# A change to a kernel

A Trainium2 kernel in raw Bass. Each change is traced through the code before it is run; then its result is given, and at the end why.

## The inputs

From the reference program:

~~~python
D_MODEL = 1024
BATCH = 1
SEQ = 1024
DEPTH = 1
CHUNK = 64
Q_BLOCK = 128
HEAD_DIM = 64
N_HEADS_FOX = 8
N_HEADS_DSA = 8
IDX_HEADS = 8
IDX_DIM = 64
TOPK_MAX = 256
ROPE_THETA = 10000.0
N_GROUPS = 4
EXPERTS_PER_GROUP = 8
N_EXPERTS = N_GROUPS * EXPERTS_PER_GROUP
TOP_K_INNER = 2
D_EXPERT = 512
EPS = 1e-6
W_FOX = N_HEADS_FOX * HEAD_DIM
W_DSA = N_HEADS_DSA * HEAD_DIM
IN_SPLITS = (W_FOX, W_FOX, W_FOX, N_HEADS_FOX,
             W_DSA, HEAD_DIM, HEAD_DIM,
             IDX_HEADS * IDX_DIM, IDX_DIM, IDX_HEADS,
             D_MODEL, D_MODEL)
IN_COLS = 3 * W_FOX + N_HEADS_FOX + W_DSA + 2 * HEAD_DIM + IDX_HEADS * IDX_DIM + IDX_DIM + IDX_HEADS + 2 * D_MODEL
POOL_WINDOWS = (2, 4, 8, 16)
POOL_GROUPS = len(POOL_WINDOWS)
POOL_WIDTH = D_MODEL // 2
POOL_GROUP_DIM = POOL_WIDTH // POOL_GROUPS
RNN_WIDTH = D_MODEL
RNN_HEADS = 16
RNN_HEAD_DIM = RNN_WIDTH // RNN_HEADS
RNN_CONV = 4
LRU_C = 8.0
D_FF = 3 * D_MODEL
FFN_CONV = 3
PLE_DIM = 256
N_BRANCH = 2
def setup_inputs(seed=0):
    out = dict(first_inputs(seed))
    for name, value in second_inputs(seed + 1).items():
        if name != "x":
            out[name + "_2"] = value
    return out
def setup_inputs(seed=0):
    import zlib
    import numpy as np
    out = dict(_drawn_inputs(seed))
    spreads = {}
    factors = {'norm1_g': 4.293,
     'b_gate': 8.0,
     'qn_fox': 8.0,
     'kn_fox': 8.0,
     'qn_dsa': 8.0,
     'kn_dsa': 8.0,
     'router_b_grp': 33.189,
     'router_b_exp': 30.842,
     'b_rg_gates_2': 21.748,
     'ffn_conv_b_2': 5.176,
     'g_ple_gate_2': 8.0,
     'g_ple_post_2': 3.818,
     'norm2_g': 3.838,
     'g_mix_pre_2': 2.877,
     'g_mix_post_2': 3.319,
     'pool_scale_2': 3.786,
     'g_ffn_post_2': 3.512}
    for name, (base, spread) in spreads.items():
        noise = np.random.default_rng([zlib.crc32(name.encode()), seed]).standard_normal(out[name].shape)
        drawn = base * np.exp(spread * noise) if base else spread * noise
        out[name] = __import__('jax').numpy.asarray(drawn.astype(out[name].dtype))
    for name, factor in factors.items():
        out[name] = (out[name] * factor).astype(out[name].dtype)
    return out
~~~

## The kernel

This version passes the check below. Parts that the changes do not touch are left out, as marked.

~~~python
from contextlib import ExitStack
import numpy as np
import concourse.bass as bass
from concourse import mybir
F32 = mybir.dt.float32
F32R = mybir.dt.float32r
BF16 = mybir.dt.bfloat16
I32 = mybir.dt.int32
ACT = mybir.ActivationFunctionType
ALU = mybir.AluOpType
AX = mybir.AxisListType
ds = bass.ds
P = 128
D = 1024
T = 1024
KD = D // P
NB = T // P
HALF = 512
# ... lines 19 to 26 left out
D_FF = 3072
# ... lines 28 to 39 left out
class Chain:
# ... lines 41 to 49 left out
    def enter(self, i, per):
        self.off, self.start, self.per = i * per, self.n, per
# ... lines 52 to 87 left out
def program(nc, A, out):
    alloc = nc.alloc_sbuf_tensor_at
    sems, suffix = {}, ""
    def S(name):
        if name not in sems:
            sems[name] = nc.alloc_semaphore(name=name + suffix)
        return sems[name]
# ... lines 95 to 104 left out
    o_bh, o_bl, o_c = o_b, o_b + 32768, o_b + 65536
    o_t = place(16384)
    wraw = alloc("wraw", [P, 2, KD, P], F32, offset=o_raw)
# ... lines 108 to 113 left out
    C = alloc("C", [P, KD, T], F32, offset=o_c)
    TT = alloc("TT", [P, 4, T], F32, offset=o_t)
    def small(name, shape, dt=F32):
        n = int(np.prod(shape[1:])) * (2 if dt == BF16 else 4)
        return alloc(name, shape, dt, offset=place((n + 31) // 32 * 32))
# ... lines 119 to 138 left out
    def vecd(name, j):
        return VEC[:, ds(j + VCOL[name], 1)]
# ... lines 141 to 239 left out
    pwh = alloc("pwh", [P, 4, P], F32R, offset=o_bh + 22528)
    pwl = alloc("pwl", [P, 4, P], F32R, offset=o_bh + 24576)
    Bl2 = alloc("Bl2", [P, 4, T], F32R, offset=o_bl + 16384)
    Cl = alloc("Cl", [P, KD, T], F32R, offset=o_c)
# ... lines 244 to 250 stand in the diff
    T4h = alloc("T4h", [P, 4, HALF], F32R, offset=o_bh + 16384)
# ... lines 252 to 260 stand in the diff
    upl = alloc("upl", [P, 2, KD, P], F32R, offset=o_bl + 8192)
    hidh = [alloc(f"hidh{i}", [P, T], F32R, offset=o_c + 24576 + 4096 * i) for i in range(2)]
    PR = alloc("PR", [P, NB, 256], F32, offset=o_bh)
# ... lines 264 to 269 left out
    acc = [nc.alloc_psum_tensor(f"acc{i}", [P, T], F32) for i in range(2)]
    XX = nc.alloc_psum_tensor("XX", [P, T], F32)
    X = [XX[:, i * HALF:(i + 1) * HALF] for i in range(2)]
    Y = nc.alloc_psum_tensor("Y", [P, T], F32)
# ... lines 274 to 283 left out
    hidTh = dram("hidTh", [D_FF, T])
    hidTl = dram("hidTl", [D_FF, T])
# ... lines 286 to 298 left out
    WUP = A["w_up_2"][0].rearrange("(k p) n -> p k n", p=P)
# ... lines 300 to 321 left out
    def product_run(pe, n0, n, ih, il, k=KD, k0=0):
        with pe.Fori(0, n // 2) as i:
# ... lines 324 to 327 left out
    def load(sp, n, r, src, k=KD, m=P, first=False, part=0):
        if not first:
            sp.wait_ge(w_lo, n - 1)
        sp.dma_start(wraw[:, r, 0:k, part:part + m], src).then_inc(w_land[r], 16)
    def load_run(sp, n0, n, src_of, k=KD):
        with sp.Fori(0, n // 2) as i:
            for r in range(2):
                load(sp, n0 + 2 * i + r, r, src_of(2 * i + r), k)
    def split(pool, n, r, land, k=KD, m=P, first=False, hi=whi, lo=wlo):
        ch = chain(pool, "pool")
# ... lines 338 to 340 left out
        ch(pool.tensor_tensor(hi[:, r, 0:k, 0:m], wraw[:, r, 0:k, 0:m], one[:, 0:1].unsqueeze(2).broadcast_to([P, k, m]),
                              ALU.mult))
        pool.tensor_tensor(lo[:, r, 0:k, 0:m], wraw[:, r, 0:k, 0:m], hi[:, r, 0:k, 0:m].bitcast(F32),
                           ALU.subtract).then_inc(w_lo, 1)
    def split_run(pool, n0, n, k=KD):
        ch = chain(pool, "pool")
        with pool.Fori(0, n // 2) as i:
            ch.enter(i, 2)
# ... lines 349 to 351 left out
    def product(pe, n, r, ih, il, k=KD, k0=0, m=P, free=None, ready=None, after=None, hi=whi, lo=wlo, arrived=None):
        hr = r if hi is whi else 0
        pe.wait_ge(w_lo, n + 1)
        if free is not None:
            pe.wait_ge(acc_free[r], free)
        for j in range(k):
            if arrived is not None and j % 2 == 0:
                pe.wait_ge(S(f"hid_in{arrived % 2}_{j // 2}"), 64 * (arrived // 2 + 1))
            if ready is not None:
                pe.wait_ge(ready[0], ready[1] + j + 1)
# ... lines 362 to 367 left out
            if after is not None and j < k - 1:
                after(j)
        last.then_inc(w_used, 1)
        if after is not None:
# ... lines 372 to 374 left out
    def ada_rows(dve, ch, total, rows, k, to=None, first=0):
        if k == first:
            ch(dve.tensor_scalar(total, rows, cact[:, 1, k:k + 1], None, ALU.mult))
        else:
            ch(dve.scalar_tensor_tensor(total if to is None else to, rows, cact[:, 1, k:k + 1], total, ALU.mult, ALU.add))
# ... lines 380 to 387 left out
        ch = chain(pool, "pool")
# ... lines 389 to 396 left out
        ch(pool.affine_select(out=causb[:], in_=causb[:], compare_op=ALU.is_ge, fill=NEG, base=0,
                              pattern=[[-1, P]], channel_multiplier=1))
        ch(pool.affine_select(out=strict[:], in_=strict[:], compare_op=ALU.is_gt, fill=0.0, base=0,
                              pattern=[[1, P]], channel_multiplier=-1))
# ... lines 401 to 427 left out
    def _(pe):
# ... lines 429 to 434 left out
        for m in range(KD):
            free = take(m % 2)
            if free is not None:
# ... lines 438 to 452 left out
        shift = [acc[1][:, 0:1]] + [XX[:, HALF * (m > 2) + m:HALF * (m > 2) + m + 1] for m in range(1, KD)]
# ... lines 454 to 456 left out
        for m in range(KD):
# ... lines 458 to 463 left out
            if m == 0:
                for h in range(2):
                    pe.matmul(XX[:, h * HALF:h * HALF + KD], ident[:], bs[:, 9, :], start=True, stop=False)
    @block.scalar
    def _(act):
        ch = chain(act, "act")
# ... lines 470 to 489 left out
    def _(dve):
        ch = chain(dve, "dve")
# ... lines 492 to 496 left out
        def rows(q, k):
            dve.wait_ge(S(f"ada_land{k}" if q else f"m_land{k}"), 16)
            end = k == SUMMED[q][-1]
            ada_rows(dve, ch, XX[:], adaraw[q][:, k, :], k, TT[:, 2 + q, :] if end else None, SUMMED[q][0])
# ... lines 501 to 555 left out
        ch = chain(act, "act")
        act.wait_ge(S(mean_done[0]), mean_done[1])
        ch(act.activation(r, Y[:], ACT.Ln, bias=eps[:]))
        ch(act.activation(r, r, ACT.Exp, scale=-0.5))
        act.sem_inc(S(tag + "_root"), 1)
    def newton_step(dve, ch, tag, r, t, to=None):
# ... lines 562 to 564 left out
        ch(dve.scalar_tensor_tensor(r if to is None else to, t, 1.5, r, ALU.add, ALU.mult))
    def tokens(h):
        return slice(h * HALF, (h + 1) * HALF)
    def product_half(pe, r, h, ih, il, done, ready=None, after=None, hi=whi, lo=wlo):
        for j in range(KD):
            if ready is not None:
                pe.wait_ge(ready[0], ready[1] + j + 1)
            o = acc[r][:, tokens(h)]
            pe.matmul(o, hi[:, r, j, :], ih[:, j, tokens(h)], start=(j == 0), stop=False)
            pe.matmul(o, hi[:, r, j, :], il[:, j, tokens(h)], start=False, stop=False)
            last = pe.matmul(o, lo[:, r, j, :], ih[:, j, tokens(h)], start=False, stop=(j == KD - 1))
            if after is not None and j < KD - 1:
                after(j)
        last.then_inc(done, 1)
        if after is not None:
            after(KD - 1)
    def mean_half(pe, h, squares, first, last, done):
        pe.matmul(Y[:, tokens(h)], meanD[:], squares[:, tokens(h)], start=first, stop=last).then_inc(done, 1)
    def root_half(act, tag, r, h, mean, done="_mean"):
        ch = chain(act, "act")
        act.wait_ge(S(tag + done), mean)
        ch(act.activation(r[:, tokens(h)], Y[:, tokens(h)], ACT.Ln, bias=eps[:]))
# ... lines 587 to 594 left out
    def high_half(act, tag, m, h, gain):
        act.activation(Ah[:, m, tokens(h)], C[:, m, tokens(h)], ACT.Copy, scale=gain(m)).then_inc(S(tag + "_hi"), 1)
# ... lines 597 to 642 left out
        ch = chain(dve, "dve")
# ... lines 644 to 827 left out
        ch = chain(act, "act")
# ... lines 829 to 954 left out
        ch = chain(dve, "dve")
# ... lines 956 to 982 left out
        z, e, l, t, fz, before = (FZ[:, k, :, :] for k in (0, 1, 2, 3, 4, 5))
# ... lines 984 to 1120 left out
    def _(pe):
# ... lines 1122 to 1154 left out
        def values(u):
            kind, j, b = units[u]
            pair = u // NB
            if u == 0:
                pe.wait_ge(S("q_normed"), 12)
            if pair and b % 4 == 0:
                pe.wait_ge(S("o_out"), 2 * (pair - 1) + b // 4 + 1)
            q = pair - 2
            if b == 0 and 0 <= q < 4:
                pe.wait_ge(S("o_out"), 2 * pair)
# ... lines 1165 to 1187 left out
        ch = chain(dve, "dve")
# ... lines 1189 to 1257 left out
        ch = chain(act, "act")
# ... lines 1259 to 1300 left out
        ch = chain(dve, "dve")
# ... lines 1302 to 1307 left out
    def _(sp):
# ... lines 1309 to 1312 left out
        def gate_pair(m, r):
            for g in range(2):
                sp.dma_start(TT[:, 2 * r + g, :], gates1[ds(m * P + g * D, P), :]).then_inc(S(f"gate_in{r}"), 16)
# ... lines 1316 to 1395 left out
        ch = chain(dve, "dve")
# ... lines 1397 to 1437 left out
    def _(act):
        ch = chain(act, "act")
# ... lines 1440 to 1449 left out
        for m in range(KD):
            if m:
                gained(m - 1)
            if m == KD - 1:
                act.wait_ge(S("shift_row_ps"), 1)
                act.wait_ge(w_used, N0["wout"] + 8)
                act.activation(SHROW[:], XX[:], ACT.Copy).then_inc(S("shift_row"), 1)
# ... lines 1457 to 1511 left out
        ch = chain(act, "act")
# ... lines 1513 to 1517 left out
        ch(act.activation(root2, root2, ACT.Exp, scale=-0.5))
# ... lines 1519 to 1540 left out
        ch = chain(pool, "pool")
# ... lines 1542 to 1548 left out
        ch = chain(dve, "dve")
# ... lines 1550 to 1599 left out
        upto, taken_by, after, before = (rNt[:, k, :] for k in range(4))
# ... lines 1601 to 1786 left out
    def _(act):
# ... lines 1788 to 1830 left out
        for j in range(2):
            act.wait_ge(w_land[j], landed[N0["pool"] + j])
            act.activation(whi[:, j, :, :], wraw[:, j, :, :], ACT.Copy).then_inc(S("pool_hi"), 1)
        result(end)
        act.wait_ge(w_land[0], landed[N0["pool"] + 2])
        act.activation(whi2[:, 0, :, :], wraw[:, 0, :, :], ACT.Copy).then_inc(S("pool_hi"), 1)
# ... lines 1837 to 1839 left out
    def _(dve):
# ... lines 1841 to 1854 left out
        def place(s):
            dve.wait_ge(S("ys_free"), s + 1)
            dve.tensor_copy(IDD[:], DST[:, ds(s, 1)]).then_inc(S("slot_dst"), 1)
# ... lines 1858 to 1865 left out
        def slot(s, first=False, last=False):
# ... lines 1867 to 1872 left out
            if not last:
                dve.wait_ge(S("xs_in"), s * 16 + 32)
                dve.tensor_copy(IDC[:], IDX[:, ds(s + 2, 1)]).then_inc(S("slot_rows"), 1)
# ... lines 1876 to 1887 left out
        def low_pool(j, hi, lo):
            dve.wait_ge(S("pool_hi"), j + 1)
            dve.tensor_tensor(lo, wraw[:, j % 2, :, :], hi.bitcast(F32), ALU.subtract).then_inc(w_lo, 1)
# ... lines 1891 to 1897 left out
        ch = chain(dve, "dve")
# ... lines 1899 to 1928 left out
    def _(sp):
        in2 = lambda c0: lambda j: W2[:, :, ds(j * P + c0, P)]
# ... lines 1931 to 1948 left out
        ch = chain(pool, "pool")
# ... lines 1950 to 1961 left out
    def _(pe):
# ... lines 1963 to 1978 left out
        for i in range(2 * KD):
            h, j = i // KD, i % KD
            pe.wait_ge(S("n3_lo"), i + 1)
            for r in range(2):
                o = acc[r][:, tokens(h)]
                pe.matmul(o, whi[:, r, j, :], Ah[:, j, tokens(h)], start=(j == 0), stop=False)
                pe.matmul(o, whi[:, r, j, :], Al[:, j, tokens(h)], start=False, stop=False)
                last = pe.matmul(o, wlo[:, r, j, :], Ah[:, j, tokens(h)], start=False, stop=(j == KD - 1))
# ... lines 1987 to 1996 left out
        ch = chain(act, "act")
# ... lines 1998 to 2016 left out
    def _(dve):
        ch = chain(dve, "dve")
# ... lines 2019 to 2021 left out
        for h in range(2):
            for m in range(KD + 1):
                if m < KD:
                    i = KD * h + m
                    dve.wait_ge(S("y_turned"), i + 1)
                    dve.scalar_tensor_tensor(C[:, m, tokens(h)], turn_banks[i % 4][:], MOD[:, 40 + m:41 + m],
                                             RG[:, m, tokens(h)], ALU.mult, ALU.add).then_inc(S("x2_done"), 1)
# ... lines 2029 to 2042 left out
    def _(pe):
        product_run(pe, N0["rx"], 8, Ah, Al)
        with pe.Fori(0, 8) as j:
# ... lines 2046 to 2060 left out
        def pooled_product(g):
# ... lines 2062 to 2064 left out
            for h in range(2):
                o = (Y, XX)[g % 2][:, h * HALF:(h + 1) * HALF]
# ... lines 2067 to 2078 left out
    def _(act):
        ch = chain(act, "act")
# ... lines 2081 to 2087 left out
        def gate_tile(j, r):
            act.wait_ge(S("gate_raw"), 2 * j + r + 1)
            ch(act.activation(TT[:, 2 + r, :], TT[:, 2 + r, :], ACT.Sigmoid))
            act.dma_start(gates2[ds(j * 2 * P + r * P, P), :], TT[:, 2 + r, :]).then_inc(S(f"gates2_st{r}"), 16)
# ... lines 2092 to 2113 left out
            act.sem_inc(S("mult"), 1)
# ... lines 2115 to 2117 left out
        with act.Fori(0, 7) as j:
            ch.enter(j, 11)
# ... lines 2120 to 2132 left out
    def _(dve):
        ch = chain(dve, "dve")
# ... lines 2135 to 2142 left out
        def pooled_unit(i):
# ... lines 2144 to 2146 left out
            step = i - (0, 3, 7, 12)[g]
            s = TT[:, g % 2, :]
            if step == 0:
                dve.wait_ge(S("u_out"), g + 1)
                ch(dve.tensor_tensor(UP[:, g, :], UP[:, g, :], R3, ALU.mult))
            elif step <= g + 1:
                widen(g, 2 ** (step - 1), (step - 1) % 2)
# ... lines 2154 to 2168 left out
        def low(j):
            weights = bdr[:, :, ds(j, 1), :].rearrange("p g a n -> p g (a n)")
# ... lines 2171 to 2198 left out
        def tile(j, last):
# ... lines 2200 to 2204 left out
            ch(dve.tensor_scalar(RZ, RZ, sp8[:, 0, ds(j, 1)], None, ALU.mult))
# ... lines 2206 to 2223 left out
        def pooled_out(g):
# ... lines 2225 to 2227 left out
            ch(dve.tensor_scalar(TT[:, 2, :], (Y, XX)[g % 2][:], vec("pool_scale_2", g), None, ALU.mult))
# ... lines 2229 to 2246 left out
            dve.wait_ge(S("lru_hi"), j + 1)
            ch(dve.tensor_tensor(Cl[:, j, :], C[:, j, :], Bh[:, j, :].bitcast(F32), ALU.subtract))
            dve.sem_inc(S("lru_lo"), 1)
    UP_PAIRS = D_FF // P
# ... lines 2251 to 2276 stand in the diff
        def weights(m):
            load(sp, 2 * m + N0["mix"], 0, WPO[:, :, ds(m * P, P)], k=4)
            load(sp, 2 * m + N0["mix"] + 1, 1, WRO[:, :, ds(m * P, P)])
        def gate_pair(m, r):
            for g in range(2):
                sp.dma_start(TT[:, 2 * r + g, :], gates2[ds(m * P + g * D, P), :]).then_inc(S(f"gate_in{r}"), 16)
# ... lines 2283 to 2289 left out
        with sp.Fori(1, 4) as i:
# ... lines 2291 to 2294 left out
        load_run(sp, N0["wo"], 4, lambda m: WO[:, :, ds(m * P, P)])
        sp.wait_ge(w_used, N0["mix"] + 16)
        for r in range(2):
            sp.dma_start(uraw_first[:, r, :, :], WUP[:, :, r * D_FF:r * D_FF + P]).then_inc(S("uraw_first"), 16)
        sp.wait_ge(S("x2T_st"), 16 * KD)
        sp.dma_start(RG[:], tiles(x2T)).then_inc(S("x2T_in"), 16)
        load_run(sp, N0["wo"] + 4, 4, lambda m: WO[:, :, ds(m * P + HALF, P)])
        for r in range(2):
            sp.wait_ge(w_lo, N0["wo"] + 7 + r)
            sp.dma_start(wraw[:, r, :, :], WUP[:, :, P + r * D_FF:P + r * D_FF + P]).then_inc(S("uraw_first"), 16)
    @block.gpsimd
    def _(pool):
        ch = chain(pool, "pool")
        with pool.Fori(0, 8) as i:
            ch.enter(i, 2)
# ... lines 2310 to 2313 left out
        def first_tile(r):
# ... lines 2315 to 2317 left out
            pool.sem_inc(S("u_first"), 1)
        pool.wait_ge(S("uraw_first"), 32)
        for m in range(4, 8):
            if m < 6:
                first_tile(m - 4)
# ... lines 2323 to 2329 stand in the diff
        fourth_sum(pool, 1, 1)
        last_low(pool, 1, 1)
        def sums(m, odd, land):
            pool.wait_ge(S(f"uraw{odd}"), land)
            first_sums(pool, m, odd)
            third_sum(pool, m, odd, US4)
            fourth_sum(pool, m, odd)
# ... lines 2337 to 2344 stand in the diff
        pe.wait_ge(S("n4_sq7"), h + 1)
        mean_half(pe, h, TT[:, 1, :], False, True, S("n4_mean"))
    @block.tensor
    def _(pe):
        pe.wait_ge(S("py_lo"), 4)
        product(pe, N0["mix"], 0, Bl, Bl2, 4, free=take(0))
        product(pe, N0["mix"] + 1, 1, Bh, Cl, free=take(1), ready=(S("lru_lo"), 0))
        with pe.Fori(0, 7) as m:
# ... lines 2353 to 2356 left out
        product(pe, N0["wo"], 0, Ah, Al, free=take(0), ready=(S("merged"), 0))
# ... lines 2358 to 2366 left out
        product_half(pe, 0, 1, Ah, Al, w_used, after=mean4)
# ... lines 2368 to 2370 left out
    def _(dve):
        ch = chain(dve, "dve")
        with dve.Fori(0, 4) as i:
            ch.enter(i, 8)
# ... lines 2375 to 2388 left out
    def _(act):
        ch = chain(act, "act")
        with act.Fori(0, 4) as i:
# ... lines 2392 to 2395 left out
    lo_tok, hi_tok = tokens(0), tokens(1)
    T_sum = (lambda k: C[:, 4 + k, hi_tok], lambda k: C[:, 4 + k, lo_tok], lambda k: C[:, k, lo_tok], lambda k: C[:, k, hi_tok])
    T_hi = (lambda k: T2h[:, k, :], lambda k: T4h[:, k, :], lambda k: Ah[:, k, hi_tok], lambda k: T3h[:, k, :])
    T_lo = (lambda k: T2l[:, k, :], lambda k: T4l[:, k, :], lambda k: Al[:, k, hi_tok], lambda k: T3l[:, k, :])
    X11 = (lambda k: Ah[:, k, lo_tok], lambda k: Al[:, k, lo_tok])
    X21 = (lambda k: Ah[:, 4 + k, lo_tok], lambda k: Al[:, 4 + k, lo_tok])
    X22 = (lambda k: Ah[:, 4 + k, hi_tok], lambda k: Al[:, 4 + k, hi_tok])
    XT2, XT4, XT1, XT3 = (tuple(f) for f in zip(T_hi, T_lo))
    UBANKS = [[X[0], X[1], Y[:, lo_tok], Y[:, hi_tok]],
# ... lines 2405 to 2411 stand in the diff
            act.wait_ge(S("std_used"), 2)
        else:
            act.wait_ge(S("u_used"), 7 * m - 7 + i + 1)
        if i in (1, 2, 3, 5):
            act.wait_ge(S("u_sums"), 4 * m + {2: 1, 1: 2, 3: 3, 5: 4}[i])
        act.activation(UWH[:, i, :, :], weight_source(i, uraw[odd], first), ACT.Copy).then_inc(S("u_hi"), 1)
    def weight_low(dve, m, i, odd, first=False):
        dve.wait_ge(S("u_hi"), 7 * m + i + 1)
        dve.tensor_tensor(UWL[:, i, :, :], weight_source(i, uraw[odd], first), UWH[:, i, :, :].bitcast(F32), ALU.subtract)\
           .then_inc(S("u_lo"), 1)
    def conv_first(act, n, p, stored):
        act.wait_ge(S("ug"), n + 1)
        act.wait_ge(S(f"hid_st{p}"), stored)
        act.activation(hidden(p), ug[:], ACT.Identity, bias=vecd("ffn_conv_b_2", n), scale=vecd("ffn_conv_w_2", n + 48))\
# ... lines 2426 to 2429 left out
    def hidden_high(act, n, p):
        act.wait_ge(S("hid"), n + 1)
        act.activation(hidh[p][:], hidden(p), ACT.Copy).then_inc(S("hid_hi"), 1)
    gain5 = lambda m: vec("g_ffn_pre_2", m)
    R4, R5 = TT[:, 2, :], TT[:, 3, :]
    @block.scalar
    def _(act):
        ch = chain(act, "act")
# ... lines 2438 to 2445 left out
        def sixth(h):
            if h == 0:
                act.wait_ge(S("wo_half"), 1)
                act.wait_ge(S("n4_sum"), 5)
                act.wait_ge(S("u_first"), 2)
            else:
                act.wait_ge(w_used, N0["wo"] + 7)
            act.activation(TT[:, 0, tokens(h)], acc[0][:, tokens(h)], ACT.Square).then_inc(S("n4_sq"), 1)
            ch(act.activation(C[:, 6, tokens(h)], acc[0][:, tokens(h)], ACT.Copy))
            if h == 1:
                act.sem_inc(acc_free[0], 1)
        def seventh(h):
# ... lines 2458 to 2462 left out
            act.activation(TT[:, 1, tokens(h)], acc[1][:, tokens(h)], ACT.Square).then_inc(S("n4_sq7"), 1)
            ch(act.activation(C[:, 7, tokens(h)], acc[1][:, tokens(h)], ACT.Copy))
# ... lines 2465 to 2467 left out
        def row5(h, m):
            x, t = RG[:, m, tokens(h)], tokens(h)
# ... lines 2470 to 2472 left out
                act.wait_ge(S("n5_sum"), KD * h + m - 1)
            act.activation(TT[:, m % 2, t], x, ACT.Square).then_inc(S("n5_sq"), 1)
            act.activation(C[:, m, t], x, ACT.Copy, scale=gain5(m)).then_inc(S("n5_scaled"), 1)
# ... lines 2476 to 2481 stand in the diff
        seventh(0)
        root_half(act, "n4", R4, 0, 2)
        sixth(1)
# ... lines 2485 to 2495 left out
        root_half(act, "n5", R5, 0, KD, "_sum")
        second_high(1)
        root_half(act, "n5", R5, 1, 2 * KD, "_sum")
        act.wait_ge(S("x3T_st0"), 16 * 4)
        for k in range(4):
            sum_high(0, k)
        act.wait_ge(S("x3T_st1"), 16 * 4)
        for k in range(4):
# ... lines 2504 to 2523 stand in the diff
            if land is not None:
                act.wait_ge(S(f"uraw{1 - p}"), land)
                weight_high(act, n + 1, 0, 1 - p)
            gelu(act, n, 1 - p)
            if land is not None:
                weight_high(act, n + 1, 1, 1 - p)
            hidden_high(act, n, 1 - p)
            if land is not None:
                for i in range(2, 7):
                    weight_high(act, n + 1, i, 1 - p)
        for i in range(4, 7):
            weight_high(act, 1, i, 1, True)
            if i == 4:
# ... lines 2537 to 2551 stand in the diff
        hidden_high(act, UP_PAIRS - 1, 0)
    @block.vector
    def _(dve):
        ch = chain(dve, "dve")
# ... lines 2556 to 2562 left out
        def seventh(h):
            dve.wait_ge(S("n4_sq"), 7 + h)
            ch(dve.tensor_tensor(TT[:, 2, tokens(h)], TT[:, 2, tokens(h)], TT[:, 0, tokens(h)], ALU.add))
            dve.sem_inc(S("n4_sum"), 1)
        def added(h, m):
            c, x = C[:, m, tokens(h)], RG[:, m, tokens(h)]
            ch(dve.scalar_tensor_tensor(c, c, vec("g_mix_post_2", m), R4[:, tokens(h)], ALU.mult, ALU.mult))
# ... lines 2570 to 2573 left out
        def t1(k):
            dve.wait_ge(S("n5_scaled"), KD + k + 1)
            dve.tensor_tensor(C[:, k, lo_tok], C[:, k, hi_tok], C[:, k, lo_tok], ALU.subtract).then_inc(S("t_sum"), 1)
        def t3(k):
            dve.wait_ge(S("n5_scaled"), KD + 4 + k + 1)
            dve.tensor_tensor(C[:, k, hi_tok], C[:, 4 + k, hi_tok], C[:, k, hi_tok], ALU.subtract).then_inc(S("t_sum"), 1)
        def t2(k):
            dve.wait_ge(S("t_sum"), k + 1)
            dve.tensor_tensor(C[:, 4 + k, hi_tok], C[:, 4 + k, hi_tok], C[:, k, lo_tok], ALU.subtract).then_inc(S("t_sum"), 1)
        def t4(k):
            dve.wait_ge(S("t_sum"), 8 + k + 1)
            dve.tensor_tensor(C[:, 4 + k, lo_tok], C[:, 4 + k, lo_tok], C[:, 4 + k, hi_tok], ALU.subtract).then_inc(S("t_sum"), 1)
        def sum_low(q, k):
            dve.wait_ge(S("t_hi"), 4 * q + k + 1)
            dve.tensor_tensor(T_lo[q](k), T_sum[q](k), T_hi[q](k).bitcast(F32), ALU.subtract).then_inc(S("t_lo"), 1)
        def second_low(r):
            dve.wait_ge(S("second_hi"), r + 1)
            dve.tensor_tensor(wlo[:, r, :, :], wraw[:, r, :, :], whi[:, r, :, :].bitcast(F32), ALU.subtract)\
               .then_inc(S("u_first"), 1)
# ... lines 2593 to 2616 left out
        newton_half(dve, ch, "n5", R5, R4, 0)
# ... lines 2618 to 2620 left out
        newton_half(dve, ch, "n5", R5, R4, 1)
        dve.sem_inc(S("n5_root_used"), 1)
        for k in range(4):
            t4(k)
            sum_low(0, k)
        for k in range(4):
            sum_low(1, k)
        R5h = [R5[:, lo_tok], R5[:, hi_tok]]
        dve.sem_inc(S("u_lo"), 6)
        dve.sem_inc(S("u_mid"), 3)
        for p in range(2):
            dve.sem_inc(S(f"hid_st{p}"), 32)
        def conv(n, p):
            g = hidden(p)
            dve.wait_ge(S("conv_first"), n + 1)
            for back in range(1, 3):
                ch(dve.scalar_tensor_tensor(g[:, back:], ug[:, 0:T - back], vecd("ffn_conv_w_2", n + 24 * (2 - back)),
# ... lines 2638 to 2645 stand in the diff
                dve.sem_inc(S("hid"), 1)
            if step == 2:
                dve.wait_ge(S("hid_hi"), n + 1)
                dve.tensor_tensor(hidden(p), hidden(p), hidh[p][:].bitcast(F32), ALU.subtract).then_inc(S("hid_lo"), 1)
        dve.wait_ge(S("t_lo"), 8)
# ... lines 2651 to 2735 stand in the diff
            if weights:
                weight_low(dve, n + 1, 4, 1 - p)
            result_12(n, p)
            if weights:
                weight_low(dve, n + 1, 5, 1 - p)
# ... lines 2741 to 2752 stand in the diff
    def hid_store(sp, n, p):
        sp.wait_ge(S("hid_lo"), n + 1)
        sp.dma_start(hidTh[ds(n * P, P), :], hidh[p][:].bitcast(F32)).then_inc(S(f"hid_st{p}"), 16)
        sp.dma_start(hidTl[ds(n * P, P), :], hidden(p)).then_inc(S(f"hid_st{p}"), 16)
# ... lines 2757 to 2763 left out
    LAST = 7 * BLOCKS
    @block.sync
    def _(sp):
        for m in range(KD):
# ... lines 2768 to 2779 stand in the diff
            sp.wait_ge(S("u_last_lo"), n + 1)
            raw(n + 2, p)
            hid_store(sp, n, 1 - p)
        for n in range(1, BLOCKS - 1):
            pair(n, n % 2)
        hid_store(sp, BLOCKS - 1, 0)
        sp.wait_ge(S("u_lo"), 6 * BLOCKS + 6)
        sp.wait_ge(S("u_last_lo"), BLOCKS + 1)
# ... lines 2788 to 2793 left out
        hid_store(sp, UP_PAIRS - 2, 1)
# ... lines 2795 to 2798 left out
    def _(pe):
        def part(i, bank, x, start, ready=None, after=None):
            for k in range(4):
                if ready is not None:
                    pe.wait_ge(S(ready[0]), ready[1] + k + 1)
                pe.matmul(bank, UWH[:, i, k, :], x[0](k), start=(start and k == 0), stop=False, skip_group_check=not start)
                pe.matmul(bank, UWH[:, i, k, :], x[1](k), start=False, stop=False, skip_group_check=not start)
                last = pe.matmul(bank, UWL[:, i, k, :], x[0](k), start=False, stop=(k == 3), skip_group_check=not start)
                if k == 3:
                    last.then_inc(S("u_used"), 1)
                if after is not None:
# ... lines 2810 to 2815 left out
        for h in range(2):
            for r in range(2):
                if h == 0:
                    pe.wait_ge(S("u_first"), r + 1)
# ... lines 2820 to 2842 stand in the diff
            part(1, b, XT2, True, ready[0])
            pe.wait_ge(S("u_lo"), 6 * n + 3)
            part(2, c, XT1, True, ready[2])
            pe.wait_ge(S("u_lo"), 6 * n + 4)
            part(3, d, XT3, True, ready[3])
            pe.wait_ge(S("u_lo"), 6 * n + 5)
            pe.wait_ge(S("u_p1"), n + 1)
            part(4, a, X21, False)
            pe.wait_ge(S("u_lo"), 6 * n + 6)
            pe.wait_ge(S("u_mid"), 3 * n + 2)
            part(5, c, X22, False)
            pe.wait_ge(S("u_last_lo"), n + 1)
# ... lines 2855 to 2863 stand in the diff
            for r in range(2):
                if part == 0:
                    pe.wait_ge(w_lo, n + r + 1)
                    pe.wait_ge(acc_free[r], take(r))
                for j in range(4 * part, 4 * part + 4):
                    if j % 2 == 0:
                        pe.wait_ge(S(f"hid_in0_{j // 2}"), 64)
                    for h in range(2):
                        o = acc[r][:, tokens(h)]
                        pe.matmul(o, whi[:, r, j, :], ih[:, j, tokens(h)], start=(j == 0), stop=False)
                        pe.matmul(o, whi[:, r, j, :], il[:, j, tokens(h)], start=False, stop=False)
                        last = pe.matmul(o, wlo[:, r, j, :], ih[:, j, tokens(h)], start=False, stop=(j == KD - 1))
                if part:
                    last.then_inc(w_used, 1)
    CH = D_FF // D
    p_banks = (XX, Y)
    for c in range(CH):
        n0 = N0[f"down{c}"]
        @block.sync
        def _(sp):
            for m in range(KD):
                if c or m >= 2:
                    load(sp, n0 + m, m % 2, WDN[:, c * KD:(c + 1) * KD, m * P:(m + 1) * P])
                if c == 0 and m == 2:
                    hid_store(sp, UP_PAIRS - 1, 0)
# ... lines 2889 to 2902 left out
            if c == CH - 1:
                for t in range(2):
                    sp.wait_ge(w_lo, N0["plep"] + t - 1)
                    sp.dma_start(wraw[:, t, :, :].rearrange("p (k m) n -> p k (m n)", k=2),
                                 WPP[:, :, t * HALF:(t + 1) * HALF]).then_inc(w_land[t], 16)
                load_run(sp, N0["pleg"], 8, lambda m: WPG[:, :, ds(m * P, P)])
# ... lines 2909 to 2914 left out
        def _(pe):
            hi, lo = ((Ah, Al), (Bh, Bl))[c % 2]
            if c == 0:
                pe.wait_ge(S("up_done"), BLOCKS)
# ... lines 2919 to 2932 left out
        def _(dve):
            ch = chain(dve, "dve")
            if c == 0:
                for m in range(KD):
                    if m == 6:
                        for p in range(2):
                            dve.wait_ge(S(f"hid_st{p}"), 32 + 32 * UP_PAIRS // 2)
# ... lines 2940 to 2942 left out
            elif c < CH - 1:
                with dve.Fori(0, 4) as i:
                    ch.enter(i, 2)
# ... lines 2946 to 2950 left out
                    ch.leave(4)
            else:
                for m in range(KD):
# ... lines 2954 to 2959 stand in the diff
                            dve.wait_ge(S("p_hi"), k + 1)
                            ch(dve.tensor_tensor(pTl[:, k, :], p_banks[k][:], pTh[:, k, :].bitcast(F32), ALU.subtract))
                            dve.sem_inc(S("p_lo"), 1)
# ... lines 2963 to 2982 left out
    def _(pe):
# ... lines 2984 to 3013 left out
        product(pe, N0["pleg"], 0, Bh, Bl, free=take(0), ready=(S("n7_lo"), 0), after=square_mean)
# ... lines 3015 to 3024 left out
        ch = chain(act, "act")
# ... lines 3026 to 3073 left out
    def _(dve):
        ch = chain(dve, "dve")
# ... lines 3076 to 3078 left out
        newton_step(dve, ch, "n6", R6, TT[:, 3, :], XX[:])
        dve.sem_inc(S("n6_root_used"), 1)
        dve.wait_ge(S("x3T_in"), 16 * KD)
        for m in range(KD + 1):
            if m < KD:
                ch(dve.scalar_tensor_tensor(C[:, m, :], C[:, m, :], vec("g_ffn_post_2", m), XX[:], ALU.mult, ALU.mult))
# ... lines 3085 to 3170 left out
~~~

## The check

Each version is built for the chip and then run in the instruction-level simulator with its race detector on. The run must end, and the outputs must be finite and agree with the reference within bounds. A version can fail by a data race, a semaphore race, a deadlock, NaN or inf, wrong values, a read of memory that it has not written, or a refusal by the build. The simulator fills memory that was never written with NaN and refuses most reads of bytes that still belong to an earlier tile. The race detector takes semaphore waits and drains, with what follows from them, as order. Queue order serves between TensorE's matmuls and transposes, except in the row-tile case below; on another engine it does not order a compute instruction's write after an earlier compute instruction's read, whatever the distance. It also counts as data races, when nothing orders them, two engines on one PSUM bank and 32-partition quadrant, reads included; two matmuls from different row tiles of one tiling mode into one bank and quadrant; and two Pool instructions in which different Q7 cores both read or both write the same 16 partitions, the cores being counted from each operand's start partition. A wait on an engine's compute instruction covers its earlier compute instructions. Most reads of SBUF or PSUM bytes last written under another tensor's name are refused, padding included.

## Change 1, to the kernel above

~~~diff
--- before.py
+++ after.py
@@ -244,7 +244,6 @@
     UWH = alloc("UWH", [P, 7, 4, P], F32R, offset=o_bl)
     UWL = alloc("UWL", [P, 7, 4, P], F32R, offset=o_bl + 14336)
     US = alloc("US", [P, 2, 4, P], F32, offset=o_bl + 28672)
-    uraw = [alloc("uraw0", [P, 2, KD, P], F32, offset=o_c + 8192), wraw]
     uraw_first = alloc("uraw_first", [P, 2, KD, P], F32, offset=o_c + 24576)
     T2h = alloc("T2h", [P, 4, HALF], F32R, offset=o_bh)
     T2l = alloc("T2l", [P, 4, HALF], F32R, offset=o_bh + 8192)
@@ -252,9 +251,10 @@
     T4l = alloc("T4l", [P, 4, HALF], F32R, offset=o_bh + 24576)
     T3h = alloc("T3h", [P, 4, HALF], F32R, offset=o_whi)
     T3l = alloc("T3l", [P, 4, HALF], F32R, offset=o_wlo)
-    ue = alloc("ue", [P, HALF], F32, offset=o_c)
-    uf = alloc("uf", [P, HALF], F32, offset=o_c + 2048)
-    up1 = [alloc("up10", [P, HALF], F32, offset=o_c + 4096), TT[:, 1, HALF:T]]
+    ue, US4, uf = C[:, 0, HALF:T], C[:, 1, HALF:T].rearrange("p (k n) -> p k n", k=4), C[:, 2, HALF:T]
+    up1 = [C[:, 3, HALF:T], TT[:, 1, HALF:T]]
+    uraw = [[C[:, q, 0:HALF].rearrange("p (k n) -> p k n", k=4) for q in range(4)],
+            [wraw[:, r, 4 * h:4 * h + 4, :] for r in range(2) for h in range(2)]]
     ug = alloc("ug", [P, T], F32, offset=o_c + 16384)
     uu = alloc("uu", [P, T], F32, offset=o_c + 20480)
     uph = alloc("uph", [P, 2, KD, P], F32R, offset=o_bl)
@@ -2251,26 +2251,23 @@
     BLOCKS = UP_PAIRS - 2
     US1, US2 = US[:, 0, :, :], US[:, 1, :, :]
     US3 = TT[:, 1, 0:HALF].rearrange("p (k n) -> p k n", k=4)
-    US4 = C[:, 1, HALF:T].rearrange("p (k n) -> p k n", k=4)
-    def quarters(raw):
-        return raw[:, 0, 0:4, :], raw[:, 0, 4:8, :], raw[:, 1, 0:4, :], raw[:, 1, 4:8, :]
     def first_sums(pool, m, odd):
-        a11, a12, a21, a22 = quarters(uraw[odd])
+        a11, a12, a21, a22 = uraw[odd]
         pool.wait_ge(S("u_lo"), 6 * m - 3)
         pool.tensor_tensor(US1, a21, a22, ALU.add).then_inc(S("u_sums"), 1)
         pool.wait_ge(S("u_sums"), 4 * m + 1)
         pool.tensor_tensor(US2, US1, a11, ALU.subtract).then_inc(S("u_sums"), 1)
     def third_sum(pool, m, odd, to):
-        a11, a12, a21, a22 = quarters(uraw[odd])
+        a11, a12, a21, a22 = uraw[odd]
         pool.wait_ge(S("u_lo"), 6 * m + 3 if to is US1 else 6 * m - 2)
         pool.tensor_tensor(to, a11, a21, ALU.subtract).then_inc(S("u_sums"), 1)
     def fourth_sum(pool, m, odd):
         pool.wait_ge(S("u_lo"), 6 * m)
         pool.wait_ge(S("u_sums"), 4 * m + 2)
-        pool.tensor_tensor(US3, quarters(uraw[odd])[1], US2, ALU.subtract).then_inc(S("u_sums"), 1)
+        pool.tensor_tensor(US3, uraw[odd][1], US2, ALU.subtract).then_inc(S("u_sums"), 1)
     def last_low(pool, m, odd):
         pool.wait_ge(S("u_hi"), 7 * m + 7)
-        pool.tensor_tensor(UWL[:, 6, :, :], quarters(uraw[odd])[3], UWH[:, 6, :, :].bitcast(F32), ALU.subtract)\
+        pool.tensor_tensor(UWL[:, 6, :, :], uraw[odd][3], UWH[:, 6, :, :].bitcast(F32), ALU.subtract)\
             .then_inc(S("u_last_lo"), 1)
     @block.sync
     def _(sp):
@@ -2323,7 +2320,7 @@
             split(pool, N0["wo"] + m, m % 2, landed[N0["wo"] + m])
         pool.sem_inc(S("u_sums"), 4)
         pool.sem_inc(S("u_last_lo"), 1)
-        pool.wait_ge(S("uraw1"), 32)
+        pool.wait_ge(S("uraw1"), 64)
         first_sums(pool, 1, 1)
         third_sum(pool, 1, 1, US1)
         pool.wait_ge(S("n5_sum"), 2 * KD)
@@ -2337,8 +2334,8 @@
             last_low(pool, m, odd)
         with pool.Fori(0, (BLOCKS - 2) // 2) as i:
             for r in range(2):
-                sums(2 * i + 2 + r, r, 32 * i + 32 + 32 * r)
-        sums(BLOCKS, 0, 32 * (BLOCKS // 2))
+                sums(2 * i + 2 + r, r, 64 * i + 64 + 64 * r)
+        sums(BLOCKS, 0, 64 * (BLOCKS // 2))
     def squares_mean(pe, h):
         pe.wait_ge(S("n4_sum"), 7 + h)
         mean_half(pe, h, TT[:, 2, :], True, False, S("n4_mean"))
@@ -2405,7 +2402,7 @@
               [acc[0][:, lo_tok], acc[0][:, hi_tok], acc[1][:, lo_tok], acc[1][:, hi_tok]]]
     hidden = lambda p: TT[:, 2 * p, :]
     def weight_source(i, raw, first):
-        a11, a12, a21, a22 = quarters(raw)
+        a11, a12, a21, a22 = raw
         return (a11, US2, US1, US1 if first else US4, a12, US3, a22)[i]
     def weight_high(act, m, i, odd, first=False):
         if first:
@@ -2476,6 +2473,11 @@
         def sum_high(q, k):
             act.wait_ge(S("t_sum"), (8, 12, 0, 4)[q] + k + 1)
             act.activation(T_hi[q](k), T_sum[q](k), ACT.Copy).then_inc(S("t_hi"), 1)
+        def plain_up(n, bank):
+            if n == 0:
+                act.wait_ge(S("t_lo"), 8)
+                act.wait_ge(S("std_used"), 2)
+            act.activation(uu[:], bank[:], ACT.Copy).then_inc(S("u_copied"), 1)
         def second_high(r):
             act.activation(whi[:, r, :, :], wraw[:, r, :, :], ACT.Copy).then_inc(S("second_hi"), 1)
         sixth(0)
@@ -2504,20 +2506,23 @@
             sum_high(1, k)
         act.sem_inc(S("u_hi"), 7)
         act.sem_inc(S("u_p1"), 1)
-        act.wait_ge(S("uraw1"), 32)
+        act.wait_ge(S("uraw1"), 64)
         weight_high(act, 1, 0, 1, True)
+        plain_up(0, acc[1])
         conv_first(act, 0, 1, 32)
+        act.wait_ge(S("std_used"), 3)
+        for k in range(4):
+            sum_high(2, k)
         weight_high(act, 1, 1, 1, True)
         weight_high(act, 1, 2, 1, True)
         gelu(act, 0, 1)
         weight_high(act, 1, 3, 1, True)
         act.wait_ge(S("u_used"), 7)
-        for q in (2, 3):
-            for k in range(4):
-                sum_high(q, k)
+        for k in range(4):
+            sum_high(3, k)
         def first_copy(n, p):
             act.wait_ge(S("u_used"), 7 * n + 1)
-            act.activation(up1[p][:], UBANKS[p][0], ACT.Copy).then_inc(S("u_p1"), 1)
+            act.activation(up1[p], UBANKS[p][0], ACT.Copy).then_inc(S("u_p1"), 1)
         def pair(n, p, land=None, stored=None):
             conv_first(act, n, 1 - p, stored)
             first_copy(n, p)
@@ -2537,15 +2542,18 @@
                 first_copy(1, 1)
         conv_first(act, 1, 0, 32)
         hidden_high(act, 0, 1)
+        act.wait_ge(S("uraw0"), 64)
+        weight_high(act, 2, 0, 0)
+        act.wait_ge(S("hid"), 1)
+        plain_up(1, Y)
         gelu(act, 1, 0)
-        act.wait_ge(S("uraw0"), 32)
-        weight_high(act, 2, 0, 0)
+        weight_high(act, 2, 1, 0)
         hidden_high(act, 1, 0)
-        for i in range(1, 7):
+        for i in range(2, 7):
             weight_high(act, 2, i, 0)
         with act.Fori(0, (BLOCKS - 2) // 2) as i:
             for r in range(2):
-                pair(2 * i + 2 + r, r, 32 * i + 64, 32 * i + 64)
+                pair(2 * i + 2 + r, r, 64 * i + 128, 32 * i + 64)
         pair(BLOCKS, 0, None, 32 * (BLOCKS // 2) + 32)
         conv_first(act, UP_PAIRS - 1, 0, 32 * ((UP_PAIRS - 1) // 2) + 32)
         gelu(act, UP_PAIRS - 1, 0)
@@ -2638,8 +2646,6 @@
                                             g[:, back:], ALU.mult, ALU.add))
             dve.sem_inc(S("conv"), 1)
         def second_half(n, p, step):
-            if step == 0:
-                ch(dve.tensor_tensor(uu[:], uu[:], R5, ALU.mult))
             if step == 1:
                 dve.wait_ge(S("gelu"), n + 1)
                 ch(dve.tensor_tensor(hidden(p), hidden(p), uu[:], ALU.mult))
@@ -2651,85 +2657,84 @@
         dve.wait_ge(S("std_used"), 1)
         ch(dve.tensor_tensor(ug[:], acc[0][:], R5, ALU.mult))
         dve.sem_inc(S("ug"), 1)
-        dve.wait_ge(S("std_used"), 2)
-        ch(dve.tensor_tensor(uu[:], acc[1][:], R5, ALU.mult))
-        dve.sem_inc(S("up_done"), 1)
+        for k in range(4):
+            sum_low(2, k)
         weight_low(dve, 1, 0, 1, True)
         conv(0, 1)
         weight_low(dve, 1, 1, 1, True)
         weight_low(dve, 1, 2, 1, True)
+        dve.wait_ge(S("u_copied"), 1)
         second_half(0, 1, 1)
+        dve.sem_inc(S("up_done"), 1)
         weight_low(dve, 1, 3, 1, True)
-        for q in (2, 3):
-            for k in range(4):
-                sum_low(q, k)
+        for k in range(4):
+            sum_low(3, k)
         weight_low(dve, 1, 4, 1, True)
         weight_low(dve, 1, 5, 1, True)
         def result_e(n, p):
             dve.wait_ge(S("u_used"), 7 * n + 2)
             dve.wait_ge(S("u_p1"), n + 1)
-            dve.tensor_tensor(ue[:], up1[p][:], UBANKS[p][1], ALU.add).then_inc(S("u_mid"), 1)
+            dve.tensor_tensor(ue, up1[p], UBANKS[p][1], ALU.add).then_inc(S("u_mid"), 1)
         def result_f(n, p):
             dve.wait_ge(S("u_mid"), 3 * n + 1)
             dve.wait_ge(S("u_used"), 7 * n + 3)
-            dve.tensor_tensor(uf[:], UBANKS[p][2], ue[:], ALU.add).then_inc(S("u_mid"), 1)
+            dve.tensor_tensor(uf, UBANKS[p][2], ue, ALU.add).then_inc(S("u_mid"), 1)
         def result_22(n, p):
             dve.wait_ge(S("u_mid"), 3 * n + 2)
             dve.wait_ge(S("u_used"), 7 * n + 4)
-            dve.tensor_tensor(uu[:, hi_tok], UBANKS[p][3], uf[:], ALU.add).then_inc(S("u_mid"), 1)
+            dve.tensor_tensor(uu[:, hi_tok], UBANKS[p][3], uf, ALU.add).then_inc(S("u_mid"), 1)
         def result_11(n, p):
             dve.wait_ge(S("u_used"), 7 * n + 5)
             ch(dve.tensor_tensor(ug[:, lo_tok], UBANKS[p][0], R5h[0], ALU.mult))
         def result_12(n, p):
             dve.wait_ge(S("u_used"), 7 * n + 6)
-            ch(dve.tensor_tensor(ug[:, hi_tok], UBANKS[p][2], ue[:], ALU.add))
+            ch(dve.tensor_tensor(ug[:, hi_tok], UBANKS[p][2], ue, ALU.add))
         def scaled_12():
             ch(dve.tensor_tensor(ug[:, hi_tok], ug[:, hi_tok], R5h[1], ALU.mult))
             dve.sem_inc(S("ug"), 1)
         def result_21(n, p):
             dve.wait_ge(S("u_used"), 7 * n + 7)
-            ch(dve.tensor_tensor(uu[:, lo_tok], UBANKS[p][3], ue[:], ALU.add))
+            ch(dve.tensor_tensor(uu[:, lo_tok], UBANKS[p][3], ue, ALU.add))
             dve.sem_inc(S("up_done"), 1)
         dve.wait_ge(S("t_lo"), 16)
         result_e(1, 1)
+        result_f(1, 1)
         ch(dve.tensor_tensor(ug[:], XX[:], R5, ALU.mult))
         dve.sem_inc(S("ug"), 1)
-        result_f(1, 1)
-        ch(dve.tensor_tensor(uu[:], Y[:], R5, ALU.mult))
-        dve.sem_inc(S("up_done"), 1)
         dve.wait_ge(S("u_mid"), 3 + 2)
         dve.wait_ge(S("u_used"), 7 + 4)
-        dve.tensor_tensor(uf[:], UBANKS[1][3], uf[:], ALU.add).then_inc(S("u_mid"), 1)
+        dve.tensor_tensor(uf, UBANKS[1][3], uf, ALU.add).then_inc(S("u_mid"), 1)
         second_half(0, 1, 2)
+        weight_low(dve, 2, 0, 0)
         conv(1, 0)
-        weight_low(dve, 2, 0, 0)
+        dve.wait_ge(S("u_copied"), 2)
+        dve.sem_inc(S("up_done"), 1)
+        weight_low(dve, 2, 1, 0)
+        result_11(1, 1)
         second_half(1, 0, 1)
         dve.wait_ge(S("u_mid"), 3 + 3)
-        ch(dve.tensor_copy(uu[:, hi_tok], uf[:]))
-        for i in (1, 2):
-            weight_low(dve, 2, i, 0)
-        result_11(1, 1)
+        ch(dve.tensor_copy(uu[:, hi_tok], uf))
+        weight_low(dve, 2, 2, 0)
         weight_low(dve, 2, 3, 0)
-        weight_low(dve, 2, 4, 0)
         result_12(1, 1)
         scaled_12()
-        weight_low(dve, 2, 5, 0)
+        weight_low(dve, 2, 4, 0)
         result_21(1, 1)
         second_half(1, 0, 2)
+        weight_low(dve, 2, 5, 0)
         def pair(n, p, weights=True):
-            second_half(n, 1 - p, 0)
             conv(n, 1 - p)
-            result_e(n, p)
             if weights:
                 weight_low(dve, n + 1, 0, 1 - p)
-            result_f(n, p)
+            result_e(n, p)
             if weights:
                 weight_low(dve, n + 1, 1, 1 - p)
             second_half(n, 1 - p, 1)
+            result_f(n, p)
             if weights:
                 weight_low(dve, n + 1, 2, 1 - p)
+            second_half(n, 1 - p, 2)
             result_22(n, p)
-            second_half(n, 1 - p, 2)
             if weights:
                 weight_low(dve, n + 1, 3, 1 - p)
             result_11(n, p)
@@ -2741,12 +2746,11 @@
             scaled_12()
             result_21(n, p)
         with dve.Fori(0, (BLOCKS - 2) // 2) as i:
-            ch.enter(i, 16)
+            ch.enter(i, 14)
             for r in range(2):
                 pair(2 * i + 2 + r, r)
             ch.leave((BLOCKS - 2) // 2)
         pair(BLOCKS, 0, False)
-        second_half(UP_PAIRS - 1, 0, 0)
         conv(UP_PAIRS - 1, 0)
         for step in (1, 2):
             second_half(UP_PAIRS - 1, 0, step)
@@ -2768,12 +2772,13 @@
             sp.wait_ge(S("n4_added"), KD + m + 1)
             sp.dma_start(x3T[m * P:(m + 1) * P, :], RG[:, m, :]).then_inc(S(f"x3T_st{m // 4}"), 16)
         def raw(n, p):
-            for r in range(2):
-                sp.dma_start(uraw[p][:, r, :, :], WUP[:, :, ds((n + 1) * P + r * D_FF, P)]).then_inc(S(f"uraw{p}"), 16)
+            for q in range(4):
+                sp.dma_start(uraw[p][q], WUP[:, 4 * (q % 2):4 * (q % 2) + 4, ds((n + 1) * P + (q // 2) * D_FF, P)])\
+                  .then_inc(S(f"uraw{p}"), 16)
         sp.wait_ge(S("u_first"), 4)
         raw(1, 1)
         hid_store(sp, 0, 1)
-        sp.wait_ge(S("t_lo"), 16)
+        sp.wait_ge(S("t_lo"), 12)
         raw(2, 0)
         def pair(n, p):
             sp.wait_ge(S("u_lo"), 6 * n + 6)
@@ -2820,23 +2825,28 @@
                     pe.wait_ge(acc_free[r], taken[r])
                 product_half(pe, r, h, Ah, Al, S("std_used") if h else S("up_half"),
                              (S("n5_lo"), KD * h) if r == 0 else None, None if r else square_mean(h), uph, upl)
-        for r, bank in ((0, XX), (1, Y)):
-            pe.wait_ge(S("u_first"), r + 3)
-            if r:
-                pe.wait_ge(S("n5_root_used"), 1)
-            for j in range(KD):
-                for h in range(2):
-                    o = bank[:, tokens(h)]
+        for h in (1, 0):
+            for r, bank in ((0, XX), (1, Y)):
+                if h:
+                    pe.wait_ge(S("u_first"), r + 3)
+                    if r:
+                        pe.wait_ge(S("n5_root_used"), 1)
+                o = bank[:, tokens(h)]
+                for j in range(KD):
                     pe.matmul(o, whi[:, r, j, :], Ah[:, j, tokens(h)], start=(j == 0), stop=False)
                     pe.matmul(o, whi[:, r, j, :], Al[:, j, tokens(h)], start=False, stop=False)
                     last = pe.matmul(o, wlo[:, r, j, :], Ah[:, j, tokens(h)], start=False, stop=(j == KD - 1))
-            if r == 0:
+            if h:
                 last.then_inc(S("std_used"), 1)
             else:
                 last.then_inc(S("u_used"), 7)
         def pair(n, p, ready=(None, None, None, None)):
             a, b, c, d = UBANKS[p]
-            pe.wait_ge(S("up_done"), n)
+            if ready[0] is None:
+                pe.wait_ge(S("up_done"), n)
+            else:
+                pe.wait_ge(S("ug"), 1)
+                pe.wait_ge(S("u_copied"), 1)
             pe.wait_ge(S("u_lo"), 6 * n + 1)
             part(0, a, X11, True)
             pe.wait_ge(S("u_lo"), 6 * n + 2)
@@ -2855,9 +2865,9 @@
             pe.wait_ge(S("u_mid"), 3 * n + 3)
             part(6, d, XT4, False, ready[1])
         pair(1, 1, tuple(("t_lo", 4 * q) for q in range(4)))
-        with pe.Fori(0, (BLOCKS - 2) // 4) as i:
-            for r in range(4):
-                pair(4 * i + 2 + r, r % 2)
+        with pe.Fori(0, (BLOCKS - 2) // 2) as i:
+            for r in range(2):
+                pair(2 * i + 2 + r, r)
         pair(BLOCKS, 0)
     def product_two(pe, n, ih, il):
         for part in range(2):
@@ -2954,6 +2964,7 @@
                     dve.wait_ge(w_used, m + n0 + 1)
                     ch(dve.tensor_tensor(C[:, m, :], acc[m % 2][:], C[:, m, :], ALU.add))
                     dve.sem_inc(acc_free[m % 2], 1)
+                    ch(dve.tensor_tensor(C[:, m, :], C[:, m, :], R5, ALU.mult))
                     dve.sem_inc(S("down"), 1)
                     if m == 0:
                         for k in range(2):
~~~

### Trace

1. The diff, in order.
 - Allocations: `uraw0`, `ue`, `uf` and `up10` go as named tensors. `ue, US4, uf` and `up1[0]` become `C[:, 0..3, HALF:T]`. `uraw` becomes lists of four quarters, on `C[:, q, 0:HALF]` and on `wraw`.
 - Pool sums: index the quarters directly; the `uraw` waits go from 32 to 64 per load.
 - Act: new `plain_up` (uu, `u_copied`); `sum_high(2)` moves up behind `std_used` 3; the block 2 weights are reordered.
 - DVE: R5 no longer scales `uu`; sums and results are reordered; `ch.enter(i, 14)`.
 - SP: four DMAs per load; `t_lo` wait 12.
 - PE: standard product runs with halves outermost; `pair(1)` waits `ug` and `u_copied`; loop unrolled by 2.
 - Down: `C` times R5 in the last chunk.

2. Are the quarters the same data? Old order was raw[0,0:4], raw[0,4:8], raw[1,0:4], raw[1,4:8]. New DMA q takes rows `4*(q%2)` and column block `q//2`, and the wraw list runs r outer, h inner. They agree. Each destination is [P,4,128], 2048 bytes, and those of `uraw[0]` each lie within one half row of C. The halves q lo and hi are disjoint, so a load never touches ue, US4, uf or up1[0].

3. Do the counts follow? raw(1,1) brings uraw1 to 64, raw(3,1) to 128; raw(2,0) brings uraw0 to 64.
 - Act `pair(2,0,128)` needs block 3 in uraw1: 128. `pair(3,1,128)` needs block 4 in uraw0: 128.
 - Pool m=2 waits 64, m=3 waits 128, m=22 waits 64*11=704, and uraw0 is loaded for 2,4..22, eleven times.
 Each wait is the full sum of all loads issued so far on its semaphore.

4. Does raw(2,0) overwrite `T_sum(2)` in `C[:, k, lo]` too soon? t_lo runs q=0,1,2 to 12, and `sum_low` waits `t_hi`, so act's reads are covered; t2's reads are earlier on DVE. Twelve suffices.

5. US4 is `C[:, 1, hi]`, which also holds T3 sum k=1. Pool's `third_sum(2)` waits only `u_lo` 10, reached by `weight_low(1,3)`, which precedes `sum_low(3)`. With t_lo at 12, may Pool write while DVE reads? Pool first waits `uraw0` 64. SP issues `raw(2,0)` after `hid_store(sp, 0, 1)`, which waits `hid_lo` 1, incremented by `second_half(0, 1, 2)`. That is on DVE after `wait_ge(S("t_lo"), 16)`. So the write is behind all T3 reads, and the same path protects US1 from `first_sums(2)`.

6. PE's halves. `if h:` stands outside the r loop, so h=1 gives `std_used` one increment (2 to 3) and h=0 gives `u_used` 7 once. `sum_high(2)` writes `Ah[:, k, hi]` after std_used 3, when both r have read the hi tokens; h=0 reads only lo. `T3h` lies on whi, still read by h=0; `sum_high(3)` keeps `u_used` 7. Each half is one bank with its own j=0 start, and Y's `n5_root_used` wait comes at h=1, r=1, before any Y write.

7. `plain_up(0, acc[1])` writes uu, which is C row 5. T2 and T4 sums there are read until t_lo 8; it waits that, and std_used 2. DVE waits `u_copied` 1 before `second_half(0,1,1)`. `pair(1)` writes acc banks after `ug` 1 (acc[0] read) and `u_copied` 1 (acc[1] read). `plain_up(1, Y)` follows `hid` 1, after DVE's read of uu, and act's own `u_used` 7. DVE waits u_copied 2, then raises up_done to 2, after its own XX read; pair(2) waits 2. Act's copy of Y, DVE's read of XX and `pair(1)`'s writes to acc are on separate banks.

8. Can the prologue lock? Act: weight_high(1,0), plain_up, conv_first(0), std_used 3, sum_high(2), weights 1 and 2, gelu(0), weight 3, u_used 7, sum_high(3), weight 4, first_copy(1,1), weights 5 and 6, conv_first(1), hidden_high(0).
 - DVE: ug, sum_low(2), low 0, conv(0), lows 1 and 2, step 1, low 3, sum_low(3), lows 4 and 5, e, f, ug(1).
 - Pool's third_sum(1) needs u_lo 9, which is lows 0 to 2, before weight 3.
 - conv_first(1) needs ug 2: e wants u_used 9 and u_p1 2, f wants u_used 10; parts 0 to 2 want u_lo 7 to 9 and t_lo at most 12. All are met earlier.
 - Then step 2 of unit 0 gives hid_lo, SP loads, act does weight_high(2,0), DVE low(2,0), conv(1), act plain_up and gelu(1). Weight_high(2,1) needs u_sums 10: Pool's 8 plus two.
 - result_11 wants u_used 12; part 4 wants u_lo 11 and u_p1 2. result_21 wants u_used 14; part 6 wants u_last_lo 2 and u_mid 6.
 No cycle appears.

9. A middle trip, n=10, p=0. DVE: conv, low 0, e, low 1, step 1, f, low 2, step 2, result_22. Act: conv_first, first_copy, weight 0, gelu, weight 1, hidden_high, weights 2 on. Low 1 needs act only up to gelu, whose conv is done; low 2 needs hidden_high, whose `hid` is given by step 1. uu hi is written by result_22 after step 1 has read it; ue is rewritten after the chained result_21; uf after u_mid 31, past result_22(9). Chained calls per pair: conv 2, step 1, results 11, 12, scaled, 21: 7, twice 14. It matches `enter`.

10. Last trip: PE covers 2i+2+r up to 21, then pair(22). Down waits up_done 22, one short of result_21(21)'s 23; part 5 of pair(22) waits u_mid 68, result_f(22), which follows result_21(21) on DVE.

11. Is the value kept? uu lacks R5 for every unit: both plain copies and the blocks. Gate rows still have R5 before the conv. The down product is linear per token, so R5 on the total of all chunks restores it, before `down` lets later work see C. R5 is `TT[:, 3, :]`; hidden uses rows 0 and 2, US3 and up1[1] row 1. Printed code next writes row 3 as scratch in the n6 newton step, later on DVE. Lines 2963 to 2982 are left out, so other users of row 3 in the down phase cannot be seen.

12. Names: ue, uf, US4, up1[0] and uraw0 are all written as C and read as C. New operands are SBUF views and PSUM reads by ScalarE and VectorE; Pool touches SBUF only.

13. No fault stands on the printed lines. The riskiest new access is Pool's US4 write after the relaxed t_lo wait, closed by `sp.wait_ge(S("hid_lo"), n + 1)` in `hid_store` ahead of raw(2,0). Remaining doubt is R5's row during the down phase. The forecast is a pass.

Verdict before the run: it passes the check (chance of passing: 83 in 100).

### Result

The version passed the check. It also gave the right result on a Trainium2 chip.

## Why change 1 passed

A near version deadlocked:

~~~text
DeadlockException: Deadlock detected!
simulate(): machine quiescent with 33 timeline(s) still parked — deadlock:
  core 0 I-14943: parked on SemWait { wait: SyncWait { sync_type: semaphore, id: 172, ant_name: Some("u_hi_b2"), wait_mode: sem_ge_reg, wait_value: None, wait_reg: Some("Pool_tmp_14940") }, receive_overhead_ns: 35 }
  core 0 I-15870: parked on SemWait { wait: SyncWait { sync_type: semaphore, id: 204, ant_name: Some("hid_b2"), wait_mode: sem_ge_imm, wait_value: Some(2), wait_reg: None }, receive_overhead_ns: 8 }
[cut]
~~~

From that version to this one:

~~~diff
--- before.py
+++ after.py
@@ -2548,6 +2548,7 @@
         plain_up(1, Y)
         gelu(act, 1, 0)
+        weight_high(act, 2, 1, 0)
         hidden_high(act, 1, 0)
-        for i in range(1, 7):
+        for i in range(2, 7):
             weight_high(act, 2, i, 0)
         with act.Fori(0, (BLOCKS - 2) // 2) as i:
~~~

The easiest place to break is the order on act around block 2's second weight part. DVE now runs `weight_low(dve, 2, 1, 0)` before `second_half(1, 0, 1)`. The first waits `u_hi` at 7·2+1+1 = 16; the second leads to `dve.sem_inc(S("hid"), 1)`, which brings `hid` to 2. Act's `hidden_high(act, 1, 0)` waits `hid` 2.

`u_hi` starts at 7, block 1 takes it to 14 and `weight_high(act, 2, 0, 0)` to 15. Only `weight_high(act, 2, 1, 0)` gives 16, so it must stand ahead of `hidden_high`. Here it does.

In the near version it came after. Act then waits for DVE's `hid`, and DVE for act's `u_hi`. The message shows I-15870 parked on `hid_b2` with wait value 2, which fits act's `hidden_high`. I-14943 waits on `u_hi_b2` through a Pool register: likely `last_low` inside Pool's loop, a follower. DVE's own park is not in the printed part, so that half rests on the code.

In the kernel before the change, `second_half(1, 0, 1)` stood ahead of block 2's second low part, so the late `weight_high` was safe there. The deciding rule comes from the code: each engine meets its waits in program order.

The trace in hindsight. The forecast was right. Step 8 decided it: it walked the prologue and placed `weight_high(2,1)` after `gelu(1)`, ending "No cycle appears". It left unsaid that `weight_low(2,1)` comes before `hid` 2 and that `hidden_high(1)` waits for that; step 9 stated the like dependency for the middle trips only. Step 11 rested on left-out lines for other users of `TT[:, 3, :]` in the down phase; the pass settles that doubt for the simulator, and the right result on the chip agrees.

To carry over. When a consumer engine's low part is moved ahead of the step that raises a semaphore, check that the producer engine issues the matching high part before its own wait on that semaphore, prologue trips as well as loop trips.
